# A change to a kernel

A Trainium2 kernel in Tile. Each change is traced through the code before it is run; then its result is given, and at the end why.

## The inputs

From the reference program:

~~~python
D_MODEL = 1024
BATCH = 1
SEQ = 512
DEPTH = 1
CHUNK = 64
Q_BLOCK = 128
N_MEM = 256
MIX_WIDTH = D_MODEL
FOX_WIDTH = MIX_WIDTH // 2
HGRN_WIDTH = MIX_WIDTH - FOX_WIDTH
FOX_HEAD_DIM = 64
FOX_HEADS = FOX_WIDTH // FOX_HEAD_DIM
HGRN_KEY_DIM = 128
HGRN_HEADS = HGRN_WIDTH // HGRN_KEY_DIM
HGRN_VAL_DIM = HGRN_WIDTH // HGRN_HEADS
X_HEADS = 4
X_HEAD_DIM = D_MODEL // X_HEADS
D_FF = 4 * D_MODEL
EPS = 1e-6
SPLITS = (FOX_WIDTH, FOX_WIDTH, FOX_WIDTH, FOX_HEADS, HGRN_WIDTH, HGRN_WIDTH, HGRN_WIDTH, HGRN_WIDTH)
IN_COLS = sum(SPLITS)
kernel_name = "hymba_fox_hgrn2_memory_block"
_drawn_inputs = setup_inputs
def setup_inputs(seed: int = 0) -> dict:
    key = jax.random.key(seed)
    ks = jax.random.split(key, 20)
    nrm = lambda k, shape, s: jax.random.normal(k, shape, jnp.float32) * s
    gain = lambda k, shape: 1.0 + 0.02 * jax.random.normal(k, shape, jnp.float32)
    return {
        "x": nrm(ks[0], (BATCH, SEQ, D_MODEL), 1.0),
        "mem": nrm(ks[1], (BATCH, N_MEM, D_MODEL), 1.0),
        "norm_mix_g": gain(ks[2], (DEPTH, D_MODEL)),
        "w_in": nrm(ks[3], (DEPTH, D_MODEL, IN_COLS), D_MODEL ** -0.5),
        "fox_f_bias": 1.0 + 0.1 * jax.random.normal(ks[4], (DEPTH, FOX_HEADS), jnp.float32),
        "hgrn_lb_logits": nrm(ks[5], (DEPTH + 1, HGRN_WIDTH), 0.1),
        "hgrn_norm_g": gain(ks[6], (DEPTH, HGRN_VAL_DIM)),
        "w_out": nrm(ks[7], (DEPTH, MIX_WIDTH, D_MODEL), MIX_WIDTH ** -0.5),
        "norm_x_g": gain(ks[8], (DEPTH, D_MODEL)),
        "norm_mem_g": gain(ks[9], (DEPTH, D_MODEL)),
        "w_xq": nrm(ks[10], (DEPTH, D_MODEL, D_MODEL), D_MODEL ** -0.5),
        "w_xkv": nrm(ks[11], (DEPTH, D_MODEL, 2 * D_MODEL), D_MODEL ** -0.5),
        "w_xo": nrm(ks[12], (DEPTH, D_MODEL, D_MODEL), D_MODEL ** -0.5),
        "norm_ff_g": gain(ks[13], (DEPTH, D_MODEL)),
        "w1": nrm(ks[14], (DEPTH, D_MODEL, D_FF), D_MODEL ** -0.5),
        "w2": nrm(ks[15], (DEPTH, D_FF, D_MODEL), D_FF ** -0.5),
        "final_norm_g": gain(ks[16], (D_MODEL,)),
    }
def setup_inputs(seed=0):
    import zlib
    import numpy as np
    out = dict(_drawn_inputs(seed))
    spreads = {}
    factors = {'norm_mix_g': 3.644,
     'fox_f_bias': 2.781,
     'hgrn_lb_logits': 8.0,
     'hgrn_norm_g': 6.769,
     'norm_x_g': 8.0,
     'norm_mem_g': 8.0,
     'norm_ff_g': 11.574,
     'final_norm_g': 8.212}
    for name, (base, spread) in spreads.items():
        noise = np.random.default_rng([zlib.crc32(name.encode()), seed]).standard_normal(out[name].shape)
        drawn = base * np.exp(spread * noise) if base else spread * noise
        out[name] = __import__('jax').numpy.asarray(drawn.astype(out[name].dtype))
    for name, factor in factors.items():
        out[name] = (out[name] * factor).astype(out[name].dtype)
    return out
~~~

## The kernel

This version passes the check below. Parts that the changes do not touch are left out, as marked.

~~~python
from collections import deque
from contextlib import ExitStack, nullcontext
import concourse.bass as bass
import concourse.tile as tile
from concourse import mybir
from concourse._compat import with_exitstack
from concourse.masks import make_identity
F32 = mybir.dt.float32
R = mybir.dt.float32r
U8 = mybir.dt.uint8
AF = mybir.ActivationFunctionType
ALU = mybir.AluOpType
# ... lines 13 to 15 left out
NT = S // P
D = 1024
KC = D // P
# ... lines 19 to 60 left out
):
    nc = tc.nc
    te, ve, ac, gp = nc.tensor, nc.vector, nc.scalar, nc.gpsimd
# ... lines 64 to 66 left out
    cp = ctx.enter_context(tc.tile_pool(name="cp", bufs=1))
# ... lines 68 to 70 left out
    ap_ = ctx.enter_context(tc.tile_pool(name="ap", bufs=4))
# ... lines 72 to 156 left out
    def behind(at, first, why):
        tc.add_manual_dep(at.ins, first.ins.name, order_only, reason=why)
    def split_behind(name, what, first):
        if (name, what) in at_split:
            behind(at_split[name, what], first, "split later")
        else:
            pinned[name, what] = first
    def split_made(name, what, at):
        at_split[name, what] = at
        if (name, what) in pinned:
            behind(at, pinned[name, what], "split later")
    def split_of(hi, lo, raw, name=None):
        def split(what="hl"):
            at = None
            if "h" in what:
                at = ac.activation(hi, raw, AF.Copy)
# ... lines 173 to 180 left out
        return split
# ... lines 182 to 219 left out
        stream.append(tuple([u[x] for u in units] for x in range(2)))
# ... lines 221 to 244 left out
        stream.append(tuple([u[x] for u in parts] for x in range(2)))
# ... lines 246 to 296 left out
    def next_panel():
        while len(stream) < len(specs) and sum(parts_of(i) for i in range(state["used"], len(stream) + 1)) <= 4:
            for split in load_next():
                with ahead(PW):
                    split()
# ... lines 302 to 309 left out
    def gemm_fm(ps, wt, col, ahi, alo, n=S, order=range(KC), begun=False, late=False):
# ... lines 311 to 320 left out
    def gemm_tm(ps, wt, ahi, alo, tb, nk=KC):
# ... lines 322 to 396 left out
    ac.activation(act0, zero[:, 0:1], AF.Identity)
    first = load_next((4, 2), more_x)
# ... lines 399 to 410 left out
    def rstd_of(ms, n, name, r=None, scale=1.0, eng=gp):
        e = sm(n, name + "e")
        eng.tensor_scalar(e, ms, scale, EPS, op0=ALU.mult, op1=ALU.add)
        if r is None:
            r = sm(n, name)
        gp.tensor_tensor(r, e, mhalf[:, 0:n], op=ALU.pow)
        return r
    def norm_rows(t, name):
# ... lines 419 to 423 left out
        r = rstd_of(ms[:, 0:1], 1, name + "r")
        ve.tensor_scalar(t, t, r, None, op0=ALU.mult)
# ... lines 426 to 443 left out
    park = ap_.tile([P, KC, S], F32, tag="act", name="park")
# ... lines 445 to 457 left out
        r, c = int(rc[0]), int(rc[1])
        n0 = g * HG + c * WT
        return w_xq[r * S : (r + 1) * S, n0 : n0 + WT].rearrange("(k p) n -> p k n", p=P)
    wsum = {}
    def sum_jobs(kind, g):
        block = {"u": block1, "d": block2, "q": block_q}[kind]
        shape = [P, 2, S] if kind == "d" else [P, UK, WT]
        for name in SUMS:
            wsum[kind, g, name] = drp.tile(shape, F32, name=f"ws{kind}{g}{name}")
        def first(name):
            dma = nc.sync.dma_start(wsum[kind, g, name], block(g, SUMS[name][0]))
            copied.add((kind, g, name))
            return dma
        def sums():
            for name, (_, b) in SUMS.items():
                while (kind, g, name) not in copied:
                    copies.popleft()()
                src = wsum[kind, g, b] if b in SUMS else block(g, b)
                more = {"max_dma_last_dim": 2048} if b in SUMS else {}
                yield gp.dma_start(wsum[kind, g, name], src, accum_op=ALU.add, **more)
        return [lambda name=name: first(name) for name in SUMS], sums()
    class Presum:
        def __init__(self):
            self.jobs, self.spent, self.next, self.at = deque(), 0.0, PACE[0][0], None
        def emit(self):
            while self.jobs:
                dma = next(self.jobs[0], None)
                if dma is None:
                    self.jobs.popleft()
                    continue
                sync = mybir.DependencyInfo(mybir.DependencyClass.Sync, mybir.DependencyReason.DATA)
                tc.add_manual_dep(dma.ins, self.at.ins.name, sync, reason="presum")
                if self.spent >= PACE[-1][0]:
                    tc.keep_in_program_order(dma)
                if len(self.jobs) > 1:
                    self.jobs[0], self.jobs[1] = self.jobs[1], self.jobs[0]
                return dma
        def tick(self, us, at):
            self.spent, self.at = self.spent + us, at
            while self.jobs and self.spent >= self.next:
                gap = next(gap for begin, gap in reversed(PACE) if self.next >= begin)
                if gap is None:
                    self.next = min(begin for begin, _ in PACE if begin > self.next)
                    continue
                self.emit()
                self.next += gap
            return us
    presum = Presum()
    sets = [sum_jobs("q", 1)]
    for g in range(DFF // HG):
        if g + 1 in SEVEN:
            sets.append(sum_jobs("u", g + 1))
        sets.append(sum_jobs("d", g))
    copies.extend(sets[0][0])
    for i in range(1, len(sets), 2):
        for some in zip(*(c for c, _ in sets[i : i + 2])):
            copies.extend(some)
    presum.jobs.extend(j for _, j in sets)
    ms0 = sm(NT, "ms0")
    gv = cp.tile([P, 33], F32, name="gv")
    lmx, lden = sm(4, "lmx"), sm(4, "lden")
    le = cp.tile([P, 2, 4], F32, name="le")
    lb, oml = cp.tile([P, 4], F32, name="lb"), cp.tile([P, 4], F32, name="oml")
    xps = {}
    def x_T(c):
        xps[c] = (tr, sc, pvt)[(0, 0, 1, 1, 2, 0, 0, 1)[c]](f"xn{c}")
        for tb in range(NT):
            te.transpose(xps[c][:, tb * P : (tb + 1) * P], xt[:, tb, c * P : (c + 1) * P], ident)
    def x_hi(c):
        ac.activation(hn_hi[:, c, :], xps[c], AF.Identity, scale=g_mix[:, c : c + 1])
    def x_lo(c):
        ve.scalar_tensor_tensor(hn_lo[:, c, :], xps[c], g_mix[:, c : c + 1], f(hn_hi[:, c, :]), op0=ALU.mult, op1=ALU.subtract)
    def x_park(c):
        part, dst = c // 2, park[:, c, :]
        if c % 2 == 0:
            ac.activation(dst, xps[c], AF.Copy)
        else:
            ve.tensor_copy(dst, xps[c])
        parked.add(c)
        if c ^ 1 in parked:
# ... lines 538 to 544 stand in the diff
    gmp = pvt("gmp")[:, 0:KC]
    te.transpose(gmp, gmr, ident[0:KC, 0:KC])
    g_mix = cp.tile([P, KC], F32, name="g_mix")
    with tc.manual_schedule(engines={mybir.EngineType.Activation, mybir.EngineType.DVE}):
        ve.tensor_copy(g_mix, gmp)
        x_T(0)
        for _ in range(WARM2):
            te.matmul(warm, one_w, one_x, start=True, stop=True)
        first[0]("vl")
        x_hi(0)
        x_lo(0)
        wt0 = stream[0]
        state["used"] = 1
        gfps = [mm(f"gf{i}") for i in range(2)]
        def rows_of(c, w, a, begin=False):
            for i in range(2):
                at = te.matmul(gfps[i], chunk(w, c, slice(i * P, (i + 1) * P)), a[:, c, :], start=begin, stop=False)
            return at
        rows_of(0, wt0[0], hn_hi, True)
        x_T(1)
        x_hi(1)
        first[1]("vl")
        x_lo(1)
        rows_of(0, wt0[1], hn_hi)
        rows_of(0, wt0[0], hn_lo)
        gfg = [gemm_fm(gfps[i], wt0, i * P, hn_hi, hn_lo, order=range(3, KC), begun=True) for i in range(2)]
        second, gps = [], []
        r0t = cp.tile([P, 2, NT], F32, name="r0")
        r0, r16 = r0t[:, 0, :], r0t[:, 1, :]
        def rows_T():
            gps.append(sc("gps", (P,)))
            te.transpose(gps[0], rows, ident)
        def l_soft():
            ve.tensor_copy(gv, gps[0][:, 0:33])
            ve.tensor_tensor(lmx, gv[:, 25:29], gv[:, 29:33], ALU.max)
            ve.tensor_tensor(le, gv[:, 25:33].rearrange("p (r k) -> p r k", r=2), lmx.unsqueeze(1).to_broadcast([P, 2, 4]), ALU.subtract)
            ac.activation(le, le, AF.Exp)
        def l_bounds():
            ve.tensor_tensor(lden, le[:, 0, :], le[:, 1, :], ALU.add)
            ve.reciprocal(lden, lden)
            ve.tensor_tensor(lb, le[:, 0, :], lden, ALU.mult)
            ve.tensor_scalar(oml, lb, -1.0, 1.0, op0=ALU.mult, op1=ALU.add)
        jobs = (
            (),
            (lambda: x_park(0), lambda: x_park(1)),
# ... lines 590 to 596 stand in the diff
        for c in range(KC):
            if c in (1, 2):
                rows_of(c, wt0[0], hn_hi)
                rows_of(c, wt0[1], hn_hi)
                at = rows_of(c, wt0[0], hn_lo)
                for _ in range(2):
                    presum.tick(3 * S / 2400, at)
            for g in gfg if c > 2 else ():
                next(g)
            if c + 2 < KC:
                x_T(c + 2)
                if c + 3 == KC:
                    rows_T()
                if c < 2:
                    first[c + 2]()
                x_hi(c + 2)
                x_lo(c + 2)
            for job in jobs[c]:
                job()
        for g in gfg:
            assert next(g, None) is None
        wt1 = stream[1]
        state["used"] = 2
        third = load_next()
        gfps.append(mm("gf2"))
        gf2 = gemm_fm(gfps[2], wt1, 0, hn_hi, hn_lo)
        for _ in range(GF):
            next(gf2)
        fb = cp.tile([P, FH], F32, name="fb")
        gp.tensor_copy(fb[:, 0:NT], r0)
        gp.dma_start(fb, fox_f_bias[0].partition_broadcast(P))
        pb = sc("rbc")
        for tb in range(NT):
# ... lines 630 to 636 stand in the diff
        Fg, Mv, Sa, Ag = [], [], [], []
        for hp in range(2):
            Fg.append(s4([2, S], f"F{hp}"))
            Mv.append(s4([2, S], f"mov{hp}"))
            Sa.append(s4([2, S], f"sta{hp}"))
        def kt_(h):
            return (Sa, Mv)[h % 2][h // 2][:, h % 2, :]
        def qt_(h):
            return (Mv, Sa)[h % 2][h // 2][:, h % 2, :]
        sg = [t2(f"sg{h}") for h in range(4)]
        def gate(h):
            ve.tensor_tensor(sg[h], gfps[h], rbc, ALU.mult)
            ac.activation(sg[h], sg[h], AF.Sigmoid)
        def forget(h):
            F_ = Fg[h // 2][:, h % 2, :]
            ac.activation(F_, sg[h], AF.Identity, scale=oml[:, h : h + 1], bias=lb[:, h : h + 1])
            ac.activation(kt_(h), F_, AF.Identity, scale=-1.0, bias=1.0)
# ... lines 654 to 659 stand in the diff
        third[0]()
        third[1]()
        run_now(gf3)
        gate(2)
        for h in range(3):
            forget(h)
    g_x, g_mem, g_ff, g_h = gv[:, 0:8], gv[:, 8:16], gv[:, 16:24], gv[:, 24:25]
    gate(3)
    forget(3)
    mx_hi = act_tile("mx_hi")
    nr0 = sm(NT, "nr0")
    ve.tensor_scalar(nr0, r0, -1.0, None, op0=ALU.mult)
    hsum, hdif = {}, {}
    h1, h2 = slice(0, WT), slice(WT, S)
    def token_sums():
        for c in range(KC):
            ac.activation(park[:, c, :], park[:, c, :], AF.Identity, scale=g_mix[:, c : c + 1])
        A1a, A2a, A1b, A2b = (park[:, ks, h] for ks in (slice(0, 4), slice(4, 8)) for h in (h1, h2))
        for name in "5637":
            hdif[name] = k4([4, WT], f"hd{name}")
        ve.tensor_tensor(hdif["5"], A2b, A2a, ALU.subtract)
        ve.tensor_tensor(hdif["6"], hdif["5"], A1a, ALU.add)
        ve.tensor_tensor(hdif["3"], hdif["6"], A1b, ALU.subtract)
        ve.tensor_tensor(hdif["7"], A1a, A2a, ALU.subtract)
    def token_parts():
        hs = [t.rearrange("p k (h n) -> p (k h) n", h=2) for t in (mx_hi, mx_lo)]
        for i, name in enumerate("5637"):
            hi, lo = hsum[name] = [t[:, 4 * i : 4 * i + 4, :] for t in hs]
            sign = -1.0 if name == "6" else 1.0
            ac.activation(hi, hdif[name], AF.Copy, scale=sign)
            ve.scalar_tensor_tensor(lo, hdif[name], sign, f(hi), op0=ALU.mult, op1=ALU.subtract)
        for name, ks, h in (("1", slice(0, 4), h1), ("2", slice(4, 8), h1), ("4", slice(4, 8), h2)):
            hsum[name] = hn_hi[:, ks, h], hn_lo[:, ks, h]
    for hp in range(2):
        wt = next_panel()
        if hp == 0:
            early_sum()
        if hp == 1:
            second_sum()
            token_sums()
            mx_lo = act_tile("mx_lo")
            token_parts()
        for j in range(2):
            h = 2 * hp + j
            ps = mm(f"gq{h}")
            run_now(gemm_fm(ps, wt, j * P, hn_hi, hn_lo))
            ve.tensor_tensor(qt_(h), ps, rbc, ALU.mult)
            at = ac.activation(qt_(h), qt_(h), AF.Silu)
    split_behind("5a", "h", at)
    def proj_tm(dst, n0, func, name):
        wt = next_panel()
        for tp in range(2):
            ps = mm(f"{name}{n0}{tp}", (2, WT))
            for j in range(2):
                yield from gemm_tm(ps[:, j, :], wt, hn_hi, hn_lo, 2 * tp + j)
            for j in range(2):
                tb = 2 * tp + j
                ac.activation(dst(tb, n0), ps[:, j, :], func, scale=r0[:, tb : tb + 1])
    def proj_wide(dsts, func, name):
        pss = [mm(f"{name}{tb}") for tb in range(NT - 1)] + [pvt(f"{name}3")]
        n = S // len(dsts)
        def done(tb, ps):
            for i, dst in enumerate(dsts):
                ac.activation(dst(tb), ps[:, i * n : (i + 1) * n], func, scale=r0[:, tb : tb + 1])
        yield from gemm_wide(pss, hn_hi, hn_lo, done)
    iv = [s4([2, S], f"iv{t}") for t in range(2)]
    gg = []
    fvt = []
    z = sm(32, "z")
    z3 = z.rearrange("p (t h) -> p t h", h=FH)
    def proj_ff():
        wt = next_panel()
        dst = new_fv()
        for tb in range(NT):
            ps = mm(f"gi0{tb}", (WT + FH,))
            yield from gemm_tm(ps, wt, hn_hi, hn_lo, tb)
            ac.activation(dst(tb), ps[:, 0:WT], AF.Identity, scale=r0[:, tb : tb + 1])
            ve.scalar_tensor_tensor(z3[:, tb, :], ps[:, WT : WT + FH], r0[:, tb : tb + 1], fb, op0=ALU.mult, op1=ALU.add)
    def new(lst, name):
        lst.extend((k4 if name == "gg" else s4)([2, S], f"{name}{t}") for t in range(2))
        return
        yield
    def new_fv():
        t = s4([NT, WT], f"fv{len(fvt)}")
        fvt.append(t)
        return lambda tb, n0=0: t[:, tb, :]
    U, W = [], []
    def seven(names):
        def tok(ts, tb):
            return ts[tb // 2][:, tb % 2, :]
        def done(name, t, ps):
            if name == "1":
                ac.activation(tok(iv, t), ps, AF.Identity, scale=r0[:, t : t + 1])
            elif name == "2":
                ve.scalar_tensor_tensor(tok(iv, t), ps, r0[:, t : t + 1], tok(iv, t), op0=ALU.mult, op1=ALU.add)
            elif name == "4":
                ac.activation(tok(iv, 2 + t), ps, AF.Identity, scale=r0[:, 2 + t : 3 + t])
            elif name in "56":
                ac.activation(tok(gg, t + (2 if name == "5" else 0)), ps, AF.Copy)
            else:
# ... lines 760 to 799 left out
        at = ve.tensor_tensor(Ac[hp], dgs[hp], id64.unsqueeze(1).to_broadcast([P, 8, 64]), ALU.mult)
# ... lines 801 to 803 left out
    split_behind("5a", "l", at)
    split_behind("5b", "l", at)
# ... lines 806 to 812 left out
        ac.activation(za, za, AF.Exp, scale=-1.0)
        ac.activation(za, za, AF.Ln, bias=1.0)
        ve.scalar_tensor_tensor(lf, z, 0.0, za, op0=ALU.min, op1=ALU.subtract)
        ve.tensor_copy(pre[:, 0:8], lf[:, 0:8])
        for tb in range(1, NT - 1):
# ... lines 818 to 826 left out
        for tb in range(NT):
# ... lines 828 to 833 left out
    def mixes(m):
        out_ = []
        for hp in range(2):
            mix = t2(f"mix{hp}{m}", F32, (NT, P))
            mv_ = halves(mix.rearrange("p c t -> p (c t)"), m)
            ac.activation(mv_[:, :, 0, :], halves(kt_(2 * hp), m)[:, :, 0, :], AF.Copy)
            at = ac.activation(mv_[:, :, 1, :], halves(qt_(2 * hp + 1), m)[:, :, 1, :], AF.Copy)
            out_.append(mix)
        if m == 1:
            split_behind("5b", "h", at)
        return out_
    mixed = mixes(mlev[0])
    for li, m in enumerate(mlev):
# ... lines 847 to 866 left out
        for hp, ps in enumerate(lvs):
# ... lines 868 to 875 left out
            else:
# ... lines 877 to 881 left out
                for r in (lo_, hi_):
                    ac.activation(A_[r, :, r], Ac[hp][r], AF.Copy)
                ve.tensor_copy(A_[lo_, 0:4, hi_], ps[lo_, :, 0, :])
                ve.tensor_copy(A_[hi_, 4:8, lo_], ps[hi_, :, 1, :])
            for t, first in ((Sa[hp], 0), (Mv[hp], m)):
                step, back = (S + m, S - m) if first == 0 else (S - m, S + m)
                part = bass.AP(t.tensor, t.offset + first, [list(t.ap[0]), [step, 2], [2 * m, S // (2 * m)], [1, m]])
                by = bass.AP(F_.tensor, F_.offset + m - first, [list(F_.ap[0]), [back, 2], [2 * m, S // (2 * m)], [0, m]])
# ... lines 890 to 896 left out
    def keys_behind():
        if 1 in at_k and 1 in at_step:
            order_only = mybir.DependencyInfo(mybir.DependencyClass.NoSync, mybir.DependencyReason.DATA)
            tc.add_manual_dep(at_k[1].ins, at_step[1].ins.name, order_only, reason="first step first")
    def copies_behind():
        if 0 in at_kh and NT - 2 in at_square:
            for at in at_kh[0]:
                behind(at, at_square[NT - 2], "squares first")
            at_kh[0] = []
        if at_exp2 and 3 in at_kl:
            for at, first in zip((*at_kh[3], *at_kl[3]), (at_exp2[0],) * 4 + (at_exp2[1],) * 2):
                behind(at, first, "step first")
            at_kl.pop(3)
    def fox_proj(p):
# ... lines 911 to 913 left out
        ps = mm(f"pq{p}")
        yield from gemm_fm(ps, wt, 0, hn_hi, hn_lo)
        t = ts[:, 0:S]
        ve.scalar_tensor_tensor(t, ps, 0.125, rbc, op0=ALU.mult, op1=ALU.mult)
        for j in range(2):
            r, r2 = slice(64 * j, 64 * j + 64), slice(64 - 64 * j, 128 - 64 * j)
            ac.activation(fq[p][j][r, :], t[r, :], AF.Copy)
# ... lines 921 to 925 left out
        ps = mm(f"pk{p}")
# ... lines 927 to 930 left out
        for j in range(2):
            r, r2 = slice(64 * j, 64 * j + 64), slice(64 - 64 * j, 128 - 64 * j)
            at = ac.activation(kh[r, j, :], t[r, :], AF.Copy)
            at2 = ac.activation(kh[r2, j, :], t[r, :], AF.Copy)
# ... lines 935 to 937 left out
            if (p, j) == (0, 1):
                behind(at, at_state[-1], "state first")
# ... lines 940 to 945 left out
    for hp in range(2):
# ... lines 947 to 949 left out
        at_pa = ac.activation(Ag[hp][:, 4:8, :], pa, AF.Copy)
        if hp == 1:
            split_behind("13b", "h", at_pa)
# ... lines 953 to 968 left out
    def to_mix(c, rec):
# ... lines 970 to 973 left out
        ac.activation(mx_hi[:, 4:8, cs], pr, AF.Identity, scale=g_h)
        ve.scalar_tensor_tensor(mx_lo[:, 4:8, cs], pr, g_h, f(mx_hi[:, 4:8, cs]), op0=ALU.mult, op1=ALU.subtract)
    def k_T(c):
        pk = tr(f"pk{c}", (4, P))
        for h in range(4):
            te.transpose(pk[:, h, :], kt_(h)[:, c * P : (c + 1) * P], ident)
        kts[c] = t2(f"kt{c}", F32, (4, P))
        if c == 0:
            split_behind("13b", "l", ve.tensor_copy(kts[c], pk))
        else:
            ac.activation(kts[c], pk, AF.Copy)
    kts = {}
    k_T(0)
    fill.run(F4)
    fill.until("iv")
    for c in range(NT):
        cs = slice(c * P, (c + 1) * P)
        it = iv[c // 2][:, c % 2, :].rearrange("p (h v) -> p h v", v=P)
        gt = gg[c // 2][:, c % 2, :].rearrange("p (h v) -> p h v", v=P)
        po = sc(f"po{c}", (4, P))
        for h in range(4):
            te.matmul(po[:, h, :], Ag[h // 2][:, (h % 2) * 4 + c, :], it[:, h, :], start=True, stop=c == 0)
            if c > 0:
                te.matmul(po[:, h, :], qt_(h)[:, cs], St[:, h, :], start=False, stop=True)
        if c < NT - 1:
            pst = sc(f"pst{c}", (4, P))
            for h in range(4):
                te.matmul(pst[:, h, :], kts[c][:, h, :], it[:, h, :], start=True, stop=True)
            if c < NT - 2:
                k_T(c + 1)
            with ahead(P2):
                Sn = t2(f"S{c}", F32, (4, P))
                if c == 0:
                    ve.tensor_copy(Sn, pst)
                else:
                    for h in range(4):
                        at_S = ve.scalar_tensor_tensor(
                            Sn[:, h, :], St[:, h, :], Fg[h // 2][:, h % 2, c * P : c * P + 1], pst[:, h, :], op0=ALU.mult, op1=ALU.add
                        )
                    at_state.append(at_S)
                    if c == NT - 2:
                        split_behind("14b", "l", at_S)
                St = Sn
        with ahead(P1):
            hs = sm(4, f"hs{c}")
            for h in range(4):
                j = t2(f"hj{c}{h}", F32, (P,))
                at = ac.activation(j, po[:, h, :], AF.Square, scale=128.0 ** -0.5, accum_out=hs[:, h : h + 1])
            at_square[c] = at
            if c == NT - 2:
                copies_behind()
            hr = rstd_of(hs, 4, f"hr{c}")
            rec = t2(f"rec{c}", F32, (4, P))
            for h in range(4):
                ve.scalar_tensor_tensor(rec[:, h, :], po[:, h, :], hr[:, h : h + 1], gt[:, h, :], op0=ALU.mult, op1=ALU.mult)
        if c >= NT - 2:
            to_mix(*pending)
        fill.run(H1)
        if c == NT - 2:
            fill.until("proj0")
        if c == NF:
            fox_rows(0)
        if c == MT:
            load_mem(1)
        if c == 1:
            to_mix(*pending)
        pending = (c, rec)
        fill.run(H2)
    me, me_hi, me_lo, xvh, xvl, kTh, kTl = [], [], [], [], [], [], []
    def mem_T(c0):
        ps = mm(f"mnt{c0}", (2, M))
        for c in (c0, c0 + 1):
            for t in range(2):
                te.transpose(ps[:, c - c0, t * P : (t + 1) * P], mt[t][:, c * P : (c + 1) * P], ident)
        for c in (c0, c0 + 1):
            hc, lc = chunk(me_hi, c, slice(0, M)), chunk(me_lo, c, slice(0, M))
            ac.activation(hc, ps[:, c - c0, :], AF.Identity, scale=g_mem[:, c : c + 1])
            ve.scalar_tensor_tensor(lc, ps[:, c - c0, :], g_mem[:, c : c + 1], f(hc), op0=ALU.mult, op1=ALU.subtract)
    def mem_v(j):
        if j == 0:
            xvh.extend(s4([D], f"xvh{t}", R) for t in range(2))
            xvl.extend(s4([D], f"xvl{t}", R) for t in range(2))
        js = slice(j * S, (j + 1) * S)
        def done(t, ps):
            ac.activation(xvh[t][:, js], ps, AF.Copy)
            ve.tensor_tensor(xvl[t][:, js], ps, f(xvh[t][:, js]), ALU.subtract)
        yield from gemm_wide([mm(f"xv{j}{t}") for t in range(2)], me_hi, me_lo, done)
    def mem_k(j):
        wt = next_panel()
        kT = k4([2, 2, M], f"kT{j}", R)
        whi, wlo = wt
        for i in range(2):
            ps, sl = mm(f"xk{j}{i}", (2, M)), slice(i * P, (i + 1) * P)
            for k in range(KC):
                both = me[k // 2][:, :, k % 2, :]
                te.matmul(ps, chunk(whi, k, sl), both, start=k == 0, stop=False, skip_group_check=True)
                at = te.matmul(ps[:, 0, :], chunk(wlo, k, sl), both[:, 0, :], start=False, stop=k == KC - 1, skip_group_check=True)
                yield presum.tick(3 * M / 2400, at)
            t = t2(f"xkt{j}{i}", F32, (M,))
            ac.activation(t, ps[:, 1, :], AF.Copy)
            ve.tensor_tensor(t, ps[:, 0, :], t, ALU.add)
            ac.activation(kT[:, 0, i], t, AF.Copy)
            ve.tensor_tensor(kT[:, 1, i], t, f(kT[:, 0, i]), ALU.subtract)
        kTh.append(kT[:, 0])
        kTl.append(kT[:, 1])
    pairs = [(p, tb) for p in range(4) for tb in range(NT)]
    prob, probT, fpv = {}, {}, {}
    def fox_bias(u):
        p, tb, j = u
        h, n = 2 * p + j, (tb + 1) * P
        bi = t2(f"bi{h}{tb}")
        prob[u] = bi
        ts_ = slice(tb * P, n)
        gp.tensor_scalar(bi[:, 0:n], fF[h][:, 0:n], -1.0, Ft[:, tb, h : h + 1], op0=ALU.mult, op1=ALU.add)
        gp.affine_select(out=bi[:, ts_], in_=bi[:, ts_], compare_op=ALU.is_ge, fill=NEG, base=0, pattern=[[-1, P]], channel_multiplier=1)
    def fox_scores(p, tb):
        n = (tb + 1) * P
        ts_ = slice(tb * P, n)
        kh, kl = fk[p]
        for j in range(2):
            ps = sc(f"ps{2 * p + j}{tb}")
            te.matmul(ps[:, 0:n], fq[p][j][:, ts_], kh[:, j, 0:n], start=True, stop=False)
            te.matmul(ps[:, 0:n], fq[p][j][:, ts_], kl[:, j, 0:n], start=False, stop=True)
            fox_softmax((p, tb, j), ps)
    def fox_softmax(u, ps):
        p, tb, j = u
        h, n = 2 * p + j, (tb + 1) * P
        with ahead(P3):
            b = prob[u][:, 0:n]
            mx = sm(1, f"mx{h}{tb}")
            ve.tensor_tensor_reduce(out=b, in0=ps[:, 0:n], in1=b, scale=-1.0, scalar=-NEG, op0=ALU.add, op1=ALU.min, accum_out=mx)
            den = sm(1, f"dn{h}{tb}")
            at_exp = ac.activation(b, b, AF.Exp, bias=mx, scale=-1.0, accum_out=den)
            ve.reciprocal(den, den)
            at = ve.tensor_scalar(b, b, den, None, op0=ALU.mult)
        if (p, tb) == (0, 0):
            at_step[j] = at
            if j == 1:
                keys_behind()
        if (p, tb, j) == (1, 2, 1):
            split_behind("19a", "h", at_exp)
        if (p, tb, j) == (2, 1, 1):
            at_exp2.append(at_exp)
            at_exp2.append(at)
            copies_behind()
    LATER = {(0, 1): ("16a",), (2, 1): ("21a",)}
    LATER.update({(2, 2): ("22a",), (3, 1): ("24b",), (3, 2): ("25a",), (3, 3): ("26a",)})
    def fox_T(u):
        p, tb, j = u
        h, n = 2 * p + j, (tb + 1) * P
        pt = tr(f"pt{h}{tb}")
        for sb in range(tb + 1):
            ss = slice(sb * P, (sb + 1) * P)
            te.transpose(pt[:, ss], prob[u][:, ss], ident)
        with ahead(P4):
            probT[u] = t2(f"pts{h}{tb}")
            if j == 0:
                at = ac.activation(probT[u][:, 0:n], pt[:, 0:n], AF.Copy)
            else:
                at = ve.tensor_copy(probT[u][:, 0:n], pt[:, 0:n])
        for name in LATER.get((p, tb), ()):
            split_behind(name, "hl"[j], at)
    def fox_out(p, tb):
        if tb == 0:
            fpv[p] = pvt(f"pv{p}")
        pv = fpv[p]
        ts_ = slice(tb * P, (tb + 1) * P)
        for sb in range(tb + 1):
# ... lines 1142 to 1150 left out
        if tb == NT - 1:
            at_h = ac.activation(mx_hi[:, p, :], pv, AF.Copy)
            at_l = ve.tensor_tensor(mx_lo[:, p, :], pv, f(mx_hi[:, p, :]), ALU.subtract)
            if p == 3:
                split_behind("26b", "h", at_h)
                split_behind("26b", "l", at_l)
# ... lines 1157 to 1164 left out
    for n in range(len(pairs) + 2):
        if n < len(pairs):
            p, tb = pairs[n]
            if tb == 0:
                fill.until(f"proj{p}")
                if p == 0:
                    fill.add(proj_tm(new_fv(), WT, AF.Identity, "fv"), "fv256")
# ... lines 1172 to 1208 left out
    def residual(src_hi, src_lo, g, dst, name, ssq, order, nlast, after=None, hooks={}, open_end=False):
# ... lines 1210 to 1222 left out
        def rest():
# ... lines 1224 to 1226 left out
            for c in range(KC):
# ... lines 1228 to 1236 left out
                ac.activation(hi_, src, AF.Identity, scale=g[:, c : c + 1])
# ... lines 1238 to 1253 left out
        for tb in range(NT):
# ... lines 1255 to 1261 left out
    def x1_early():
        dif.append(s4([UK, WT], "xdif"))
        dif7.append(s4([UK, WT], "xdif7"))
        for k in range(UK):
            ac.activation(dif[0][:, k, :], hTc(k)[:, h2], AF.Identity, scale=g_x[:, k : k + 1])
# ... lines 1267 to 1277 left out
    def x1_sums():
# ... lines 1279 to 1282 left out
        def step(c0, h, op):
            for k in range(UK):
                at = ve.scalar_tensor_tensor(d[:, k, :], hTc(c0 + k)[:, h], g_x[:, c0 + k : c0 + k + 1], d[:, k, :], op0=ALU.mult, op1=op)
                if (c0, h) == (UK, h1):
                    behind(at, at_max[0, 0], "first maximum first")
        def parts(name, sign):
            hi, lo = x1s[name]
            ac.activation(hi, d, AF.Copy, scale=sign)
# ... lines 1291 to 1295 left out
        for k in range(UK):
            ac.activation(hi[:, k, :], d7[:, k, :], AF.Identity, scale=g_x[:, k : k + 1])
# ... lines 1298 to 1307 left out
    def x_proj(h):
        wt = next_panel()
        for i in range(2):
# ... lines 1311 to 1313 left out
            ac.activation(a, ps, AF.Copy)
# ... lines 1315 to 1318 left out
    def q_out(h, tp, src, sign):
# ... lines 1320 to 1323 left out
        ac.activation(a, src, AF.Copy, scale=sign)
# ... lines 1325 to 1330 left out
    def q_product(g, name):
# ... lines 1332 to 1336 left out
        ps = qbank[b]
# ... lines 1338 to 1346 left out
        if name == "1":
            bank("V")
            with ahead(P1):
                at = ac.activation(qbank["V"], ps, AF.Copy)
            if (1, 1) in at_xexp:
                behind(at, at_xexp[1, 1], "softmax first")
        elif name == "2":
            split_behind("38a", "l", q_out(2 * g, 0, ps, 1.0))
        elif name == "4":
            t = t2(f"xt4{g}", F32, (2, M))
            ac.activation(t, qbank["U"], AF.Copy)
            ve.tensor_tensor(t, ps, t, ALU.add)
            q_out(2 * g, 1, t, 1.0)
        elif name == "5":
            y5s[g] = t2(f"xy5{g}", F32, (2, M))
            ac.activation(y5s[g], ps, AF.Copy)
        elif name == "6":
            with ahead(P1):
                ac.activation(qbank["Y"], ps, AF.Copy)
# ... lines 1366 to 1373 left out
    r1 = rstd_of(ms1, NT, "r1", scale=1.0 / D)
    gp.tensor_scalar(r16, r1, 1.0 / 16.0, 0.0, op0=ALU.mult, op1=ALU.add)
    def x_scores(h, tp):
        ps = sc(f"xs{h}{tp}", (2, M))
# ... lines 1378 to 1395 left out
        if (h, tp) == (2, 1):
            split_behind("39b", "h", at)
# ... lines 1398 to 1408 left out
    def x_out(h, pth, ptl):
        for vb in range(2):
# ... lines 1411 to 1413 left out
            for mc in range(2):
                te.matmul(ps, xvh[mc][:, vs], pth[:, mc, :], start=mc == 0, stop=False)
                te.matmul(ps, xvh[mc][:, vs], ptl[:, mc, :], start=False, stop=False)
                te.matmul(ps, xvl[mc][:, vs], pth[:, mc, :], start=False, stop=mc == 1)
            ac.activation(o_hi[:, c, :], ps, AF.Copy)
# ... lines 1419 to 1423 left out
        ps = tr(f"ht{c}")
        for tb in range(NT):
            te.transpose(ps[:, tb * P : (tb + 1) * P], hTc(c)[:, tb * P : (tb + 1) * P], ident)
        return ps
    def tok_copy(c, ps):
        for tb in range(NT):
            d, s_ = acc[tb][:, c * P : (c + 1) * P], ps[:, tb * P : (tb + 1) * P]
            if tb % 2 == 0 or c > 5:
                ac.activation(d, s_, AF.Copy)
# ... lines 1433 to 1440 left out
    for h in range(4):
# ... lines 1442 to 1458 left out
        for mc in range(2):
            ac.activation(pth[:, mc, :], xpT[h][mc], AF.Copy)
# ... lines 1461 to 1485 left out
    def add_unit(key, shape):
# ... lines 1487 to 1490 left out
        def load():
# ... lines 1492 to 1503 left out
            if (kind, g) == ("u", 1):
                tc.keep_in_program_order(dma)
                order_only = mybir.DependencyInfo(mybir.DependencyClass.NoSync, mybir.DependencyReason.DATA)
                tc.add_manual_dep(dma.ins, first_dma[-1].ins.name, order_only, reason="first group first")
            box.append(raw)
        def prep():
# ... lines 1510 to 1513 left out
            with ahead(0 if late else PW):
                split = split_of(unit[0], unit[1], box[0])()
                if late:
                    order_only = mybir.DependencyInfo(mybir.DependencyClass.NoSync, mybir.DependencyReason.DATA)
                    tc.add_manual_dep(split.ins, copyY[g].ins.name, order_only, reason="copy first")
# ... lines 1519 to 1543 left out
    def split_first(part, what="hl"):
# ... lines 1545 to 1564 left out
        at = order.index(key)
# ... lines 1566 to 1576 left out
    def square(ps, out_, sign=1.0):
        ac.activation(out_, ps, AF.Relu, scale=sign)
# ... lines 1579 to 1585 left out
    def mlp_up0():
# ... lines 1587 to 1589 left out
        for name in FIRST:
# ... lines 1591 to 1603 left out
            if name == "1":
                ac.activation(qa[:, :, h1], ps, AF.Copy)
            elif name == "2":
                q2_sum.append(ps)
            elif name == "5":
                y5 = t2("y50", F32, (2, HS))
                ac.activation(y5, ps, AF.Copy)
            elif name == "6":
                copyY[0] = ac.activation(bank["Y"], ps, AF.Copy)
# ... lines 1613 to 1621 left out
    def mlp_up(g):
# ... lines 1623 to 1629 left out
        def joined(out_, ps, i):
            ac.activation(out_[:, i, :], ps[:, two], AF.Copy)
            ve.tensor_tensor(out_[:, i, :], ps[:, one], out_[:, i, :], ALU.add)
        for name in PRODUCTS:
# ... lines 1634 to 1639 left out
            parts = "lh" if name in "523" else "hl"
# ... lines 1641 to 1648 left out
            if name == "1":
                open_("V")
                for v, ps in zip(bank["V"], pss):
                    ac.activation(v, ps, AF.Copy)
# ... lines 1653 to 1656 left out
            elif name == "6":
                for y, ps in zip(bank["Y"], pss):
                    copyY[g] = ac.activation(y, ps, AF.Copy)
# ... lines 1660 to 1675 left out
    def x_scaled(c):
        if c > 5:
            x67[c] = t2(f"xg{c}")
        ac.activation(x67[c] if c > 5 else hTc(c), hTc(c), AF.Identity, scale=g_ff[:, c : c + 1])
# ... lines 1680 to 1683 left out
    def x_dif(name, first, second, op, chunks):
        t = xd[name]
        for c in chunks[::2]:
            n = 1 if 6 in (c + second[0], c + (first or second)[0]) else 2
            for i in range(0, 2, n):
                o = t[:, c + i : c + i + n, :]
                a = o if first is None else x_view(c + i + first[0], n, first[1])
                ve.tensor_tensor(o, a, x_view(c + i + second[0], n, second[1]), op)
# ... lines 1692 to 1699 left out
    def x_hi_of(n, ks=slice(0, UK)):
        ac.activation(xsum[n][0][:, ks, :], xd[n][:, ks, :], AF.Copy, scale=-1.0 if n == "6" else 1.0)
# ... lines 1702 to 1724 left out
    def behind_w4(at, n):
        order_only = mybir.DependencyInfo(mybir.DependencyClass.NoSync, mybir.DependencyReason.DATA)
        tc.add_manual_dep(at.ins, at_w4[n].ins.name, order_only, reason="first group first")
    def hidden_part(g, name):
# ... lines 1729 to 1731 left out
        with ahead(PE7 if (g, name) == hb_order[-1] else 0):
            at = ac.activation(hb[:, 0], src, AF.Copy, scale=sign)
# ... lines 1734 to 1759 left out
    def mlp_down(gs):
        end = gs[-1] == NG - 1
        banks = {}
        for name in CLOSING if end else PRODUCTS:
# ... lines 1764 to 1768 left out
            for g, t in [(g, t) for t in range(2) for g in gs] if rows_first else [(g, t) for g in gs for t in range(2)]:
# ... lines 1770 to 1787 left out
                if name == "1":
                    banks["V", t] = (mm, pvt)[t](f"V{g}{t}")
                    ac.activation(banks["V", t], ps, AF.Copy)
                for rows, half, sign in goes:
                    with ahead(0 if end else PE7):
                        at = add_to(ps, rows, half, t, sign)
                    if rows_first and t == 0:
                        order_only = mybir.DependencyInfo(mybir.DependencyClass.NoSync, mybir.DependencyReason.DATA)
                        tc.add_manual_dep(at.ins, at_lo[0].ins.name, order_only, reason="last low half first")
# ... lines 1797 to 1802 left out
    def last_product(gs, banks):
# ... lines 1804 to 1813 left out
        with tc.manual_schedule(engines={mybir.EngineType.Activation, mybir.EngineType.DVE}):
# ... lines 1815 to 1819 left out
            for tb, (half, o, r_) in enumerate(deferred):
# ... lines 1821 to 1823 left out
                tc.add_manual_dep(at.ins, at_u0[0].ins.name, order_only, reason="product 4 first")
# ... lines 1825 to 1848 left out
        ve.tensor_tensor_reduce(out=o, in0=a, in1=a, scale=1.0 / D, scalar=v0, op0=ALU.mult, op1=ALU.add, accum_out=v)
# ... lines 1850 to 1855 left out
    def scale_a(tb, o, r):
        _, cs, ag = fin[tb]
        ac.activation(o[:, cs], ag, AF.Identity, scale=r)
# ... lines 1859 to 1861 left out
    def scale_b(tb, half, o, r, src=None):
# ... lines 1863 to 1870 left out
        if tb not in fin:
# ... lines 1872 to 1919 left out
    with tc.manual_schedule(engines={mybir.EngineType.Activation, mybir.EngineType.DVE}):
# ... lines 1921 to 1927 left out
        ac.activation(hi7, src7, AF.Identity, scale=g_ff[:, c : c + 1])
# ... lines 1929 to 1954 left out
        for c, ps in zip((KC - 2, KC - 1), toks):
# ... lines 1956 to 1967 left out
    def scale_rows():
        for tb in range(NT):
# ... lines 1970 to 1981 left out
        for tb in (2, 3, 0, 1):
            ac.activation(acc[tb], acc[tb], AF.Copy, scale=e2[:, tb : tb + 1])
# ... lines 1984 to 2021 left out
~~~

## The check

Each version is built for the chip and then run in the instruction-level simulator with its race detector on. The run must end, and the outputs must be finite and agree with the reference within bounds. A version can fail by a data race, a semaphore race, a deadlock, NaN or inf, wrong values, a read of memory that it has not written, or a refusal by the build. The simulator fills memory that was never written with NaN and refuses most reads of bytes that still belong to an earlier tile. Tile gives a tile its slot at its first write; tiles of one tag take their slots in the order in which the code first writes them, while other ready work may be reordered; a deadlock over slots is found when the kernel is built. The race detector takes semaphore waits and drains, with what follows from them, as order. Queue order serves between TensorE's matmuls and transposes, except in the row-tile case below; on another engine it does not order a compute instruction's write after an earlier compute instruction's read, whatever the distance. It also counts as data races, when nothing orders them, two engines on one PSUM bank and 32-partition quadrant, reads included; two matmuls from different row tiles of one tiling mode into one bank and quadrant; and two Pool instructions in which different Q7 cores both read or both write the same 16 partitions, the cores being counted from each operand's start partition. A wait on an engine's compute instruction covers its earlier compute instructions. Most reads of SBUF or PSUM bytes last written under another tensor's name are refused, padding included.

## Change 1, to the kernel above

~~~diff
--- before.py
+++ after.py
@@ -538,7 +538,7 @@
             gp.dma_start(xTd[part], park[:, 2 * part : 2 * part + 2, :])
     def x_sq(tb):
         junk = s4([D], f"x0j{tb}")
-        if tb < 2:
+        if tb < 3:
             ac.activation(junk, xt[:, tb, :], AF.Square, scale=1.0 / 32.0, accum_out=ms0[:, tb : tb + 1])
         else:
             ve.tensor_tensor_reduce(out=junk, in0=xt[:, tb, :], in1=xt[:, tb, :], scale=1.0 / D, scalar=0.0, op0=ALU.mult, op1=ALU.add, accum_out=ms0[:, tb : tb + 1])
@@ -590,7 +590,7 @@
             (first[4], lambda: second.extend(load_next())),
             (first[5], lambda: x_sq(0), lambda: x_park(3)),
             (lambda: x_park(2),),
-            (lambda: second[0]("h"), lambda: x_sq(2), lambda: second[0]("l"), lambda: x_sq(1), lambda: x_sq(3), lambda: rstd_of(ms0, NT, "r0", r0, eng=ve)),
+            (lambda: second[0]("hl"), lambda: x_sq(1), lambda: x_sq(3)),
             (lambda: second[1]("hl"), l_soft),
             (),
         )
@@ -630,7 +630,6 @@
             te.transpose(pb[:, tb * P : (tb + 1) * P], r0[:, tb : tb + 1].to_broadcast([P, P]), ident)
         rbc = cp.tile([P, S], F32, name="rbc")
         ve.tensor_copy(rbc, pb)
-        x_park(7)
         run_now(gf2)
         gfps.append(mm("gf3"))
         gf3 = gemm_fm(gfps[3], wt1, P, hn_hi, hn_lo)
@@ -654,6 +653,7 @@
         x_park(4)
         x_park(6)
         gate(0)
+        x_park(7)
         gate(1)
         l_bounds()
         x_park(5)
~~~

### Trace

1. The hunks in order.
 - Hunk 1: in `x_sq`, `if tb < 3` sends token block 2 to the ScalarE square instead of VectorE. It touches `x0j2` (pool helper `s4`) and column 2 of `ms0`.
 - Hunk 2: the sixth entry of `jobs` becomes `second[0]("hl"), x_sq(1), x_sq(3)`. Gone are the separate "h" and "l" calls, `x_sq(2)`, and `rstd_of(ms0, NT, "r0", r0, eng=ve)`. It touches `ms0[:, 2]`, `r0` and `x0j2`.
 - Hunk 3: `x_park(7)` leaves its place after `ve.tensor_copy(rbc, pb)`.
 - Hunk 4: `x_park(7)` now stands between `gate(0)` and `gate(1)`. It touches `xps[7]` (PSUM, helper `sc`), `park[:, 7, :]` and `xTd[3]`.

2. Hunk 1. The ScalarE form is Square with `scale=1.0 / 32.0`, so each element is x²/1024 and `accum_out` gives the mean over D = 1024. The VectorE form multiplies by 1/1024. The values agree, and SBUF operands are legal on both engines. As a formula the branch is fine; the open matter is who calls it with `tb` = 2.

3. Hunk 2, the loop by hand. The printed loop `for c in range(KC)` with `for job in jobs[c]` runs c = 0 to 7.
 - c = 0: empty.
 - c = 1: `x_park(0)`, `x_park(1)`.
 - c = 2: `first[4]`, then `second.extend(load_next())`.
 - c = 3: `first[5]`, `x_sq(0)`, `x_park(3)`.
 - c = 4: `x_park(2)`.
 - c = 5: `second[0]("hl")`, `x_sq(1)`, `x_sq(3)`.
 - c = 6: `second[1]("hl")`, `l_soft`.
 - c = 7: empty.

 So `x_sq` runs for 0, 1 and 3. Is block 2 squared elsewhere? No added line in the diff calls `x_sq(2)`, and no printed line does. Column 2 of `ms0` has no visible writer.

4. Hunk 2, the joined split. `second[0]("hl")` does what the two calls did, with no square between them. The printed part of `split` tests `"h" in what`; the rest is left out. The high part still comes from `ac.activation(hi, raw, AF.Copy)`. Nothing printed turns this into a fault.

5. Hunk 2, the removed `rstd_of`. With `r` given, that helper skips `sm(n, name)` and writes its last result by `gp.tensor_tensor(r, e, mhalf[:, 0:n], op=ALU.pow)`. That instruction wrote `r0`, which is `r0t[:, 0, :]` of `r0t = cp.tile([P, 2, NT], F32, name="r0")`. Is there another writer before the first read? `r0t` is created after `gfg`. From there to the read, the main code is printed: `rows_T` writes `gps`; `l_soft` writes `gv`, `lmx`, `le`; `l_bounds` writes `lden`, `lb`, `oml`; the loop calls `rows_of`, `x_T`, `x_hi`, `x_lo`, the splits and the jobs. None names `r0`. The only other printed write into `r0t` is `gp.tensor_scalar(r16, r1, ...)`, far later and into the second half, `r0t[:, 1, :]`. The suspicion stands.

6. The readers of `r0`. First comes `gp.tensor_copy(fb[:, 0:NT], r0)`, a Pool read of NT = 4 columns. Next, `te.transpose(pb[:, tb * P : (tb + 1) * P], r0[:, tb : tb + 1].to_broadcast([P, P]), ident)` builds `rbc`. Later, `nr0`, the `proj_tm` scales and `z3` use it. The `fb` copy is overwritten by the DMA of `fox_f_bias`, but the copy itself still reads the bytes, and the transposes use them for real. Putting `x_sq(2)` aside, `r0` would still be unwritten.

7. Hunks 3 and 4. `xps[7]` comes from `sc`, index 1 in the selector tuple. `x_T(7)` at c = 5 fills it, and `x_park(7)` is odd, so VectorE copies it to `park`. Could holding that PSUM tile longer block a later one? `gps` and `pb` are first written before either place, and between the old and new places the printed allocations are of `mm`, `s4` and `t2`. No printed line there takes a `sc` tile. The bank count of `sc` is left out.

8. The store to `xTd`. `if c ^ 1 in parked` formerly fired at `x_park(6)`; now 6 comes first and 7 fires it. Both halves are written before that line, so the DMA reads complete data. `token_sums`, which rewrites `park`, stands later. This closes by `parked.add(c)`.

9. Weighing. The move of `x_park(7)` and the ScalarE square are sound in the printed lines. Two results lost their producers: `ms0[:, 2]`, whose only reader went too, and `r0`, whose readers remain. The second is certain on every schedule, since no write to those bytes exists before the reads. The first failure expected is the read of `r0` as never-written memory, at the `fb` copy. If it were let through, NaN in `rbc` would follow, which ranks behind the read.

Verdict before the run: it reads memory that it has not written, or goes out of bounds (chance of passing: 2 in 100).

### Result

The version read memory that it had not written, or went out of bounds.

~~~text
RuntimeError: Attempt to read data for sbuf tensor r0_285 (id: 35) accessed memory that's uninitialized
~~~

## Trying a fix

Steps 5 and 6 of the trace found this: `r0_285` is `r0t`, whose half `r0` lost its only producer. Step 3 names the companion loss, `ms0[:, 2]`. Both calls must return to `jobs`, the square first, before the `fb` copy and the `pb` transposes read `r0`.

~~~diff
--- before.py
+++ after.py
@@ -591,5 +591,5 @@
             (first[5], lambda: x_sq(0), lambda: x_park(3)),
             (lambda: x_park(2),),
-            (lambda: second[0]("hl"), lambda: x_sq(1), lambda: x_sq(3)),
+            (lambda: second[0]("hl"), lambda: x_sq(2), lambda: x_sq(1), lambda: x_sq(3), lambda: rstd_of(ms0, NT, "r0", r0, eng=ve)),
             (lambda: second[1]("hl"), l_soft),
             (),
~~~

All four columns of `ms0` are written before `rstd_of` reads them, and `pow` writes `r0` before the loop ends, ahead of both readers. The ScalarE square of block 2, the joined split and the moved `x_park(7)` stay. The junk tiles keep their old order 0, 2, 1, 3, now with three on ScalarE. A slot conflict around the longer-held `xps[7]` could still show, but no `sc` tile is taken in the printed lines between its two places. Chance of passing: 91 in 100.

The patched version passed the check.

The run confirms that the return of both writers to the sixth `jobs` entry suffices. The message names `r0` alone; that `x_sq(2)` had to return with `rstd_of` follows from the code, as no run left it out alone. The patched version was not run on a chip. The patch cures the fault. It gives up only the bare form of that entry: three ScalarE squares, the joined split and the later `x_park(7)` stay, none of them tested alone. The next entry, at c = 6, would also precede the readers, and so would a place after the loop and before the `fb` copy, so the calls need not stand in `jobs`.

## Why change 1 failed

The rule is the checker's, shown by the message: most reads of bytes that were never written are refused. In the passing kernel the removed `rstd_of` call, last in its `jobs` entry, protected the reads after the loop. Which of them tripped is not named; likely the `fb` copy.

A chip would be harmed too: by the code, leftover bytes would become `rbc` and the row scales (not run).

The trace in hindsight. The verdict was right, by the real cause. Steps 5 and 6 decided it, and they hold. Steps 4 and 7 rested partly on left-out lines (the rest of `split`, the bank count of `sc`). The patched version keeps the joined split and the later `x_park(7)`, so its pass settles those doubts for the simulator. The other loss that step 9 named is absent there because `x_sq(2)` is back.

To carry over. When a change moves or removes calls, look for each removed call among the added ones, and for each lost writer find the remaining reads of the bytes that it wrote, here `r0`: each needs another write before it.
